# A change to a kernel

A Trainium2 kernel in raw Bass. Each change is traced through the code before it is run; then its result is given, and at the end why.

## The inputs

From the reference program:

~~~python
D_MODEL = 1024
BATCH = 1
SEQ = 256
DEPTH = 2
GRID_W = 64
CTX_LEN = 256
HEAD_DIM = 64
ROPE_THETA = 10000.0
NORM_EPS = 1e-6
Q_BLOCK = 128
ATTN_SCALE = HEAD_DIM ** -0.5
GDN_HEADS = 4
GDN_DK = 64
GDN_DV = 64
GDN_CONV = 5
GDN_CHUNK = 64
GDN_CONV_CH = 2 * GDN_HEADS * GDN_DK + GDN_HEADS * GDN_DV
MLA_HEADS = 4
MLA_Q_RANK = 256
MLA_KV_RANK = 128
MLA_NOPE = 64
MLA_ROPE = 32
MLA_V = 64
MLA_SCALE = (MLA_NOPE + MLA_ROPE) ** -0.5
SWA_HEADS = 4
SWA_KV_HEADS = 2
WINDOW = 128
GQA_HEADS = 4
GQA_KV_HEADS = 2
D_MIX = GDN_HEADS * GDN_DV + MLA_HEADS * MLA_V + SWA_HEADS * HEAD_DIM + GQA_HEADS * HEAD_DIM
IN_SPLITS = (
    GDN_HEADS * GDN_DK, GDN_HEADS * GDN_DK, GDN_HEADS * GDN_DV, GDN_HEADS * GDN_DV,
    2 * GDN_HEADS, 2 * GDN_HEADS,
    MLA_Q_RANK, MLA_KV_RANK, MLA_ROPE,
    SWA_HEADS * HEAD_DIM, SWA_KV_HEADS * HEAD_DIM, SWA_KV_HEADS * HEAD_DIM,
    GQA_HEADS * HEAD_DIM, GQA_KV_HEADS * HEAD_DIM, GQA_KV_HEADS * HEAD_DIM,
)
N_EXPERTS = 64
~~~

The reference program's inputs, by name, type and shape:

~~~text
x: float32 [1, 256, 1024]
c: float32 [1, 1024]
ctx: float32 [1, 256, 1024]
c_ctx: float32 [1024]
w_mod: float32 [2, 1024, 6144]
b_mod: float32 [2, 6144]
norm1_g: float32 [2, 1024]
norm2_g: float32 [2, 1024]
w_in: float32 [2, 1024, 2480]
gdn_conv_w: float32 [2, 5, 768]
gdn_a_log: float32 [2, 2, 4]
gdn_dt_bias: float32 [2, 2, 4]
gdn_norm_g: float32 [2, 64]
mla_qn_g: float32 [2, 256]
mla_kvn_g: float32 [2, 128]
mla_w_uq: float32 [2, 256, 384]
mla_w_ukv: float32 [2, 128, 512]
mla_qk_g: float32 [2, 2, 96]
swa_qk_g: float32 [2, 2, 64]
swa_sink: float32 [2, 4]
gqa_qk_g: float32 [2, 2, 64]
w_out: float32 [2, 1024, 1024]
router_w: float32 [2, 1024, 64]
router_bias: float32 [2, 64]
exp_w_gu: float32 [2, 64, 1024, 768]
exp_w_down: float32 [2, 64, 384, 1024]
shared_w_gu: float32 [2, 1024, 768]
shared_w_down: float32 [2, 384, 1024]
~~~

## The kernel

This version passes the check below. Parts that the changes do not touch are left out, as marked.

~~~python
from contextlib import ExitStack
import numpy as np
import concourse.bass as bass
from concourse import mybir
P = 128
D = 1024
KD = D // P
DEPTH = 2
CTX = 256
SEQ = 256
GRID_W = 64
HEADS = 4
HD = 64
# ... lines 14 to 24 left out
NE = 64
TOPK = 6
CODES = 8
DE = 384
KE = DE // P
# ... lines 30 to 35 stand in the diff
I32 = mybir.dt.int32
U32 = mybir.dt.uint32
ALU = mybir.AluOpType
ACT = mybir.ActivationFunctionType
AX = mybir.AxisListType.X
CONST = {}
# ... lines 42 to 48 left out
N_CONST = _at
NO_CODE = 1 << 20
def rope_table(rot, copies):
    rows = np.repeat(np.arange(SEQ // GRID_W), GRID_W)
    cols = np.tile(np.arange(GRID_W), SEQ // GRID_W)
    axis = rot // 2
# ... lines 55 to 58 left out
def constants():
    a = np.zeros((P, N_CONST), np.float32)
    i, j = np.arange(P)[:, None], np.arange(P)[None, :]
    def put(name, value):
        lo, hi = CONST[name]
# ... lines 64 to 87 left out
    def __init__(self, sem, steps, by=1, start=0):
        self.sem, self.by, self.start = sem, by, start
        self.base = [start + by * sum(steps[:u]) for u in range(len(steps))]
    def at(self, use, n):
        return self.base[use] + n * self.by
def build(nc, x, c, ctx, c_ctx, w_mod, b_mod, norm1_g, norm2_g, w_in, gdn_conv_w, gdn_a_log, gdn_dt_bias,
          gdn_norm_g, mla_qn_g, mla_kvn_g, mla_w_uq, mla_w_ukv, mla_qk_g, swa_qk_g, swa_sink, gqa_qk_g,
          w_out, router_w, router_bias, exp_w_gu, exp_w_down, shared_w_gu, shared_w_down, consts, out):
    with ExitStack() as stack:
        def sb(name, shape, dt=F32):
            return stack.enter_context(nc.sbuf_tensor(name, shape, dt))
        def dram(name, shape, dt=F32):
            return nc.dram_tensor(name, shape, dt, kind="Internal").ap()
        def sig(name, steps, by=1):
            return Signal(stack.enter_context(nc.semaphore(name)), steps, by)
        started = []
        def loop_sig(name, steps, by=1):
            started.append(Signal(stack.enter_context(nc.semaphore(name)), steps, by, start=by))
            return started[-1]
        OUT_TILES = [[0, 1, 2, 3]] * (DEPTH - 1) + [[2, 3]]
        ALL = [0, 1, 2, 3]
        NOUT = [len(t) for t in OUT_TILES]
        ps = [stack.enter_context(nc.psum_tensor(f"bank{i}", [P, 512], F32)) for i in range(8)]
        xs = sb("xs", [P, NT, D])
        hreg = sb("hreg", [P, NT * D])
        htreg = sb("htreg", [P, NT * D])
        modreg = sb("modreg", [P, 6 * D])
        const = sb("const", [P, N_CONST])
        A_WORDS = 27648
        arena = sb("arena", [P, A_WORDS])
        stat = sb("stat", [P, 512])
        def carve(reg, at, *dims, part=P, dt=None):
            n = int(np.prod(dims))
            v = reg[0:part, at:at + n]
            if dt is not None:
                v = v.bitcast(dt)
            names = "abcd"[:len(dims)]
            if len(dims) == 1:
                return v
            return v.rearrange(f"p ({' '.join(names)}) -> p {' '.join(names)}",
                               **{k: d for k, d in zip(names[1:], dims[1:])})
        def K(name, *dims):
            lo, hi = CONST[name]
            return carve(const, lo, *(dims or (hi - lo,)))
        ident = K("ident")
# ... lines 133 to 136 left out
        hT = carve(htreg, 0, KD, NT * P)
# ... lines 138 to 181 left out
        S = carve(arena, 6848 + 1024, HEADS, HD, part=HD)
# ... lines 183 to 208 left out
        wgu = [carve(arena, 9216 * b, KD, 2 * DE) for b in range(2)]
        wdn = [carve(arena, 9216 * b + 6144, KE, D) for b in range(2)]
# ... lines 211 to 213 left out
        onehot = [carve(arena, 384 * i, TOPK, NE) for i in range(NT)]
        ohp = carve(arena, 1536, TOPK, NE)
        scores = carve(arena, 2048, NT, NE)
        sel = carve(arena, 2304, NT, NE)
        mask = carve(arena, 2560, NT, NE)
        pos = carve(arena, 2816, NT, NE)
        top8 = carve(arena, 3072, NT, 8)
        idx8 = carve(arena, 3104, NT, 8, dt=U32)
        idxf = carve(arena, 3136, NT, 8)
        gate = sb("gate", [P, NT, 8])
        gatesum = carve(arena, 3168, NT)
# ... lines 225 to 238 stand in the diff
        hgT = [carve(htreg, 1024 * b, KD, P) for b in range(2)]
        yo = [carve(arena, 22528 + 1024 * b, D) for b in range(RING)]
        sgb = carve(modreg, 2048, DE)
# ... lines 242 to 250 stand in the diff
        U = 2 * DEPTH
        n_norm = [NT if u % 2 == 0 else NOUT[u // 2] for u in range(U)]
        phase_done = sig("phase_done", [1])
        dve_step = stack.enter_context(nc.semaphore("dve_step"))
        pool_go = stack.enter_context(nc.semaphore("pool_go"))
        pool_step = stack.enter_context(nc.semaphore("pool_step"))
# ... lines 257 to 270 left out
        hT_psum = sig("hT_psum", [2 * n for n in n_norm])
# ... lines 272 to 339 left out
        router_psum = sig("router_psum", one)
        sigmoid_ready = sig("sigmoid_ready", one)
        mask_ready = sig("mask_ready", one)
        pos_psum = sig("pos_psum", one)
        nocode_ready = sig("nocode_ready", one)
        lists_cleared = sig("lists_cleared", one, 16)
# ... lines 346 to 353 stand in the diff
        sh_aT_psum = sig("shared_actT_psum", NOUT)
        sh_aT = sig("shared_actT", NOUT)
# ... lines 356 to 383 stand in the diff
        phases = {}
        def phase_end(eng, name):
            n = phases[name] = phases.get(name, 0) + 1
            eng.drain().then_inc(phase_done.sem, 1)
            eng.wait_ge(phase_done.sem, 5 * n)
        def bc(ap, at, n):
            v = ap.unsqueeze(at)
            shape = list(v.shape)
            shape[at] = n
            return v.broadcast_to(shape)
        def heads4(ap, d=HD):
            if len(ap.shape) == 2:
                return ap.rearrange("p (g d) -> p g d", d=d)
# ... lines 397 to 416 stand in the diff
        @block.sync
        def _(sp):
            sp.dma_start(const[:], consts).then_inc(start_loaded.sem, 16)
# ... lines 420 to 452 left out
            for l in LAYERS:
# ... lines 454 to 481 left out
                sp.dma_start(sdn, shared_w_down[l].rearrange("(k p) n -> p k n", p=P)).then_inc(shared_loaded.sem, 16)
                for i, t in enumerate(OUT_TILES[l]):
                    sp.wait_ge(h_ready.sem, h_ready.at(2 * l + 1, i + 1))
# ... lines 485 to 511 stand in the diff
                    load_expert(X, e, b % 2)
                more_slots(sp, l, load_more, ["w"])
                phase_end(sp, "sp")
                for i in range(NOUT[l]):
                    if i >= 2:
                        sp.wait_ge(y_added.sem, y_added.at(l, i - 1))
                    if i == 2 or NOUT[l] == 2 and i == 1:
# ... lines 519 to 523 left out
            for i in range(2):
                sp.dma_start(out[0, tok(i), :], xs[:, 2 + i, :]).then_inc(out_stored.sem, 16)
            sp.wait_ge(out_stored.sem, 32)
        @block.tensor
        def _(pe):
            mm = pe.matmul
# ... lines 530 to 570 left out
            for l in LAYERS:
# ... lines 572 to 592 left out
                for n in range(2 * NT):
                    t, half = divmod(n, 2)
# ... lines 595 to 694 left out
                for s in range(NU[l] + 2):
# ... lines 696 to 709 left out
                    if 0 <= s - 2:
                        u = s - 2
                        _, _, v, nk = unit(u)
# ... lines 713 to 758 left out
                n_t = NOUT[l]
# ... lines 760 to 782 left out
                def slots_transposed(X, n, m, b):
                    pe.wait_ge(X["gathered"][b].sem, X["gathered"][b].at(l, uses(X, n, m) + 1))
                    pe.wait_ge(X["hT"].sem, X["hT"].at(l, n))
                    for k in range(KD):
                        last = pe.transpose(ps[k // 4][:, tok(k % 4)], hg[b][:, tok(k)], ident)
                    last.then_inc(X["hT_psum"].sem, 1)
                def gate_up(X, n, m, b):
                    pe.wait_ge(X["w"][b % 2].sem, X["w"][b % 2].at(l, RING // 2 * m + (b // 2 + 1)))
                    pe.wait_ge(X["hT"].sem, X["hT"].at(l, n + 1))
                    pe.wait_ge(X["act"].sem, X["act"].at(l, n))
                    for half in range(2):
                        for k in range(KD):
                            last = mm(ps[2 + half][:, 0:DE], hgT[b % 2][:, k, :], wgu[b % 2][:, k, DE * half:DE * (half + 1)],
                                      start=(k == 0), stop=(k == KD - 1))
                    last.then_inc(X["gu"].sem, 1)
                def down(X, n, b):
                    pe.wait_ge(X["act"].sem, X["act"].at(l, n + 1))
                    pe.wait_ge(X["aT"].sem, X["aT"].at(l, n))
                    for k in range(KE):
                        last = pe.transpose(ps[6][:, tok(k)], act_[:, tok(k)], ident)
                    last.then_inc(X["aT_psum"].sem, 1)
                    pe.wait_ge(X["aT"].sem, X["aT"].at(l, n + 1))
                    pe.wait_ge(X["y"].sem, X["y"].at(l, 2 * n))
                    for half in range(2):
                        for k in range(KE):
# ... lines 808 to 821 stand in the diff
                    gate_up(X, n, m, b)
                    down(X, n, b)
                more_slots(pe, l, pe_more, ["hT_psum", "gu", "aT_psum", "dn"])
# ... lines 825 to 827 left out
        def _(act):
            fn = act.activation
            act.wait_ge(cond_loaded.sem, 32)
            fn(scol, ccol, ACT.Silu).then_inc(cond_silu.sem, 1)
            phase_end(act, "act")
            def norm(u, tiles):
                for i, t in enumerate(tiles):
                    fn(h[:, t, :], xs[:, t, :], ACT.Square, accum_out=stat[:, i:i + 1]).then_inc(squares_ready.sem, 1)
                act.wait_ge(meansq_ready.sem, meansq_ready.at(u, 1))
                fn(stat[:, 8:8 + len(tiles)], stat[:, 4:4 + len(tiles)], ACT.Sqrt).then_inc(std_ready.sem, 1)
                for i, t in enumerate(tiles):
                    for half in range(2):
                        act.wait_ge(hT_psum.sem, hT_psum.at(u, 2 * i + half + 1))
                        fn(hT[:, 4 * half:4 * half + 4, tok(t)], ps[(2 * i + half) % 4][:].rearrange("p (k n) -> p k n", k=4),
                           ACT.Copy).then_inc(hT_ready.sem, 1)
            for l in LAYERS:
# ... lines 844 to 853 left out
                for n in range(2 * NT):
                    t, half = divmod(n, 2)
# ... lines 856 to 949 left out
                for i, t in enumerate(OUT_TILES[l]):
# ... lines 951 to 953 left out
                    fn(sgb, ps[2 * (i % 2)][:, 0:DE], ACT.Silu).then_inc(sh_silu.sem, 1)
                    act.wait_ge(sh_aT_psum.sem, sh_aT_psum.at(l, i + 1))
                    fn(actT, ps[7][:, 0:DE].rearrange("p (k n) -> p k n", k=KE), ACT.Copy).then_inc(sh_aT.sem, 1)
                    act.wait_ge(sh_dn.sem, sh_dn.at(l, i + 1))
                    fn(acc[:, t, 0:512], ps[4][:], ACT.Copy).then_inc(sh_y.sem, 1)
                phase_end(act, "act")
                def act_expert(X, l, r, e, n, m, b):
                    act.wait_ge(X["gu"].sem, X["gu"].at(l, n + 1))
                    act.wait_ge(X["act"].sem, X["act"].at(l, n))
                    fn(sgb, ps[2][:, 0:DE], ACT.Silu).then_inc(X["silu"].sem, 1)
                    act.wait_ge(X["aT_psum"].sem, X["aT_psum"].at(l, n + 1))
                    act.wait_ge(X["dn"].sem, X["dn"].at(l, n))
                    fn(actT, ps[6][:, 0:DE].rearrange("p (k n) -> p k n", k=KE), ACT.Copy).then_inc(X["aT"].sem, 1)
# ... lines 967 to 975 stand in the diff
                phase_end(act, "act")
        @block.vector
        def _(dve):
            count = [0]
            def link(ins):
                count[0] += 1
                ins.then_inc(dve_step, 1)
                dve.wait_ge(dve_step, count[0])
            tt, ts, stt, red = dve.tensor_tensor, dve.tensor_scalar, dve.scalar_tensor_tensor, dve.tensor_reduce
# ... lines 985 to 1013 left out
            for l in LAYERS:
# ... lines 1015 to 1018 left out
                for ct in range(6):
# ... lines 1020 to 1022 left out
                    for j in range(1, CONV):
                        ins = stt(o, conv_in[:, ct, :, j:j + CTX], convw[:, ct, j:j + 1], o, ALU.mult, ALU.add)
# ... lines 1025 to 1051 left out
                for b in range(NB):
# ... lines 1053 to 1061 left out
                    def done(ins):
                        ins.then_inc(g_dve.sem, 1)
                    bank = lambda i: ps[i][:].rearrange("p (h j) -> p h j", h=HEADS)
                    half = lambda i, at=0: ps[i][:, at:at + HEADS * HD].rearrange("p (h j) -> p h j", h=HEADS)
# ... lines 1066 to 1081 left out
                    dve.wait_ge(g_pe.sem, g_pe.after(l, b, "aT"))
# ... lines 1083 to 1218 left out
                n_t = NOUT[l]
# ... lines 1220 to 1225 left out
                for i in range(n_t):
                    link(tt(onehot[i], bc(K("experts"), 1, TOPK), bc(idxf[:, i, 0:TOPK], 2, NE), ALU.is_equal))
                    link(red(mask[:, i, :], onehot[i].rearrange("p k e -> p e k"), AX, ALU.add))
                    link(tt(ohp, onehot[i], bc(scores[:, i, :], 1, TOPK), ALU.mult))
                    link(red(gate[:, i, 0:TOPK], ohp, AX, ALU.add))
                dve.nop().then_inc(mask_ready.sem, 1)
                link(red(gatesum[:, 0:n_t], gate[:, 0:n_t, 0:TOPK], AX, ALU.add))
                link(dve.reciprocal(gatesum[:, 0:n_t], gatesum[:, 0:n_t]))
                link(stt(gate[:, 0:n_t, 0:TOPK], gate[:, 0:n_t, 0:TOPK], ROUTED, bc(gatesum[:, 0:n_t], 2, TOPK),
# ... lines 1235 to 1247 stand in the diff
                        dve.wait_ge(sh_aT_psum.sem, sh_aT_psum.at(l, i))
# ... lines 1249 to 1256 stand in the diff
                    dve.wait_ge(X["hT_psum"].sem, X["hT_psum"].at(l, n + 1))
                    dve.tensor_copy(hgT[b % 2][:, 0:4, :], ps[0][:].rearrange("p (k n) -> p k n", k=4))
                    dve.tensor_copy(hgT[b % 2][:, 4:8, :], ps[1][:].rearrange("p (k n) -> p k n", k=4)).then_inc(X["hT"].sem, 1)
                def times_up(X, n):
                    dve.wait_ge(X["silu"].sem, X["silu"].at(l, n + 1))
                    dve.wait_ge(X["aT_psum"].sem, X["aT_psum"].at(l, n))
                    tt(act_, sgb, ps[3][:, 0:DE], ALU.mult).then_inc(X["act"].sem, 1)
                def y_copied(X, n, m, b):
# ... lines 1265 to 1277 stand in the diff
                    times_up(X, n)
                    y_copied(X, n, m, b)
                more_slots(dve, l, dve_more, ["hT", "act", "y"])
                phase_end(dve, "dve")
                for i, t in enumerate(OUT_TILES[l]):
                    dve.wait_ge(yrow_loaded[i % 2].sem, yrow_loaded[i % 2].at(l, i // 2 + 1))
                    for k in range(TOPK):
                        ins = stt(acc[:, t, :], yrow[i % 2][:, k, :], gate[:, i, k:k + 1], acc[:, t, :], ALU.mult, ALU.add)
                        if k < TOPK - 1:
                            link(ins)
                        else:
                            ins.then_inc(y_added.sem, 1)
# ... lines 1290 to 1294 left out
        def _(pool):
# ... lines 1296 to 1299 left out
            rows_bound = pool.to_reg(NT * P - 1)
            codes_bound = pool.to_reg(NT * P * CODES - 1)
            phase_end(pool, "pool")
            for l in LAYERS:
                phase_end(pool, "pool")
                pool.memset(conv_in[:, :, :, 0:2], 0.0).then_inc(pads_ready.sem, 1)
                pool.memset(conv_in[:, :, :, CTX + 2:CTX + 4], 0.0).then_inc(pads_ready.sem, 1)
                for _ in range(7):
                    phase_end(pool, "pool")
# ... lines 1309 to 1315 stand in the diff
                pool.wait_ge(lists_cleared.sem, lists_cleared.at(l, 1))
                pool.wait_ge(addr_ready.sem, addr_ready.at(l, 1))
                for i in range(n_t):
                    for k in range(TOPK):
                        pool.indirect_dma_start(out=list_d, out_offset=bass.IndirectOffsetOnAxis(ap=addr[:, i, k:k + 1], axis=0),
                                                in_=code[:, i, k:k + 1], in_offset=None).then_inc(listed.sem, 16)
                phase_end(pool, "pool")
                def waited():
                    pool.sem_inc(pool_go, 1)
                def rows_in(b, signal):
                    pool.indirect_dma_start(out=hg[b], out_offset=None, in_=h_d,
                                            in_offset=bass.IndirectOffsetOnAxis(ap=gidx[:, b, :], axis=0),
                                            bounds_check=rows_bound, oob_is_err=False).then_inc(signal.sem, 16)
                def rows_out(b, signal):
                    pool.indirect_dma_start(out=y_d, out_offset=bass.IndirectOffsetOnAxis(ap=sidx[:, b, :], axis=0),
                                            in_=yo[b], in_offset=None, bounds_check=codes_bound, oob_is_err=False
                                            ).then_inc(signal.sem, 16)
                def gather(X, r, e, n, m, b, free):
                    pool.wait_ge(X["hT_psum"].sem, X["hT_psum"].at(l, free))
                    pool.wait_ge(X["gathered"][b].sem, X["gathered"][b].at(l, uses(X, n, m)))
                    waited()
                    pool.tensor_copy(gidx[:, b, :], lsg[:, r, bass.ds(e, 1)]).then_inc(X["g_idx"].sem, 1)
                    pool.wait_ge(X["g_idx"].sem, X["g_idx"].at(l, n + 1))
                    waited()
                    rows_in(b, X["gathered"][b])
                def scatter(X, r, e, n, m, b):
                    pool.wait_ge(X["scattered"][b].sem, X["scattered"][b].at(l, uses(X, n, m)))
                    waited()
                    pool.tensor_copy(sidx[:, b, :], lst[:, r, bass.ds(e, 1)]).then_inc(X["s_idx"].sem, 1)
                    pool.wait_ge(X["s_idx"].sem, X["s_idx"].at(l, n + 1))
# ... lines 1346 to 1374 stand in the diff
                    scatter(X, r, e, n, m, b)
                more_slots(pool, l, pool_more, ["g_idx", "s_idx"])
                phase_end(pool, "pool")
                phase_end(pool, "pool")
_INS = ["x", "c", "ctx", "c_ctx", "w_mod", "b_mod", "norm1_g", "norm2_g", "w_in", "gdn_conv_w", "gdn_a_log",
        "gdn_dt_bias", "gdn_norm_g", "mla_qn_g", "mla_kvn_g", "mla_w_uq", "mla_w_ukv", "mla_qk_g", "swa_qk_g", "swa_sink",
        "gqa_qk_g", "w_out", "router_w", "router_bias", "exp_w_gu", "exp_w_down", "shared_w_gu", "shared_w_down"]
def kernel(**inputs):
# ... lines 1383 to 1386 left out
    for name in _INS:
        a = np.ascontiguousarray(inputs[name])
        arrays[f"in_{name}"] = a
        args.append(nc.dram_tensor(f"in_{name}", a.shape, mybir.dt.from_np(a.dtype), kind="ExternalInput").ap())
    arrays["consts"] = constants()
    args.append(nc.dram_tensor("consts", [P, N_CONST], F32, kind="ExternalInput").ap())
    args.append(nc.dram_tensor("out_0", [1, SEQ, D], F32, kind="ExternalOutput").ap())
# ... lines 1394 to 1396 left out
~~~

## The check

Each version is built for the chip and then run in the instruction-level simulator with its race detector on. The run must end, and the outputs must be finite and agree with the reference within bounds. A version can fail by a data race, a semaphore race, a deadlock, NaN or inf, wrong values, a read of memory that it has not written, or a refusal by the build. The simulator fills memory that was never written with NaN and refuses most reads of bytes that still belong to an earlier tile.

## Change 1, to the kernel above

~~~diff
--- before.py
+++ after.py
@@ -30,6 +30,14 @@
 ROUTED = 2.5
 NT = 4
 MIX = 1024
+HALF = P // 2
+WHOLE = (16, 4)
+UNITS = tuple((NE + w) // 2 for w in WHOLE)
+CHUNK = 3072
+SLOTS = 9
+FIRST_SLOT = 3
+LIST1 = P * max(UNITS)
+LIST2 = NT * P * NE
 C_Z, C_A, C_B, C_MQ, C_MKV, C_MKR = 0, 256, 264, 272, 528, 656
 C_SQ, C_SV, C_GQ, C_GV = 688, 1072, 1200, 1584
 F32 = mybir.dt.float32
@@ -225,14 +233,26 @@
         posk = carve(arena, 3200, NT, 8)
         addr = carve(arena, 3232, NT, 8, dt=U32)
         code = carve(arena, 3264, NT, 8, dt=U32)
-        nocode = carve(arena, 3328, 4 * NE, dt=U32)
-        cntmax = carve(arena, 3600, 8)
+        nocode = carve(arena, 3328, (LIST1 + LIST2) // P, dt=U32)
+        cntmax = carve(arena, 3632, 8)
+        cnt = carve(arena, 3648, NE)
+        key = carve(arena, 3712, NE)
+        rank = carve(arena, 3776, NE)
+        base = carve(arena, 3840, NE)
+        cap = carve(arena, 3904, NE)
+        adr = carve(arena, 3968, NT, NE)
+        adr2 = carve(arena, 4224, NT, NE)
+        over = carve(arena, 4480, NT, NE)
+        left = carve(arena, 4736, NE)
+        next8 = carve(arena, 4800, 8)
+        beats = carve(arena, 4864, NE, NE)
         maxcnt = sb("maxcnt", [1, 8], I32)
         RING = 4
-        AHEAD = RING - 1
-        NL = NE + AHEAD + 1
-        lst = sb("lst", [P, NT, NL], U32)
-        lsg = sb("lsg", [P, NT, NL], U32)
+        eid = sb("eid", [P, NE], U32)
+        lst1 = sb("lst1", [P, max(UNITS)], U32)
+        lsg1 = sb("lsg1", [P, max(UNITS)], U32)
+        lst = sb("lst", [P, NT, NE], U32)
+        lsg = sb("lsg", [P, NT, NE], U32)
         gidx = sb("gidx", [P, RING, 1], U32)
         sidx = sb("sidx", [P, RING, 1], U32)
         hg = [carve(arena, 18432 + 1024 * b, D) for b in range(RING)]
@@ -242,9 +262,14 @@
         act_ = carve(modreg, 2048 + DE, DE)
         actT = carve(modreg, 2048 + 2 * DE, KE, P)
         yrow = [carve(arena, 6144 * b, TOPK, D) for b in range(2)]
+        chunk = [carve(arena, CHUNK * i, CHUNK) for i in range(SLOTS)]
+        up4 = [c.rearrange("p (k n) -> p k n", k=4) for c in chunk]
+        dn3 = [c.rearrange("p (k n) -> p k n", k=KE) for c in chunk]
+        slots = [carve(htreg, 2048 + 1024 * b, D) for b in range(2)]
+        outs = [carve(modreg, 1024 * b, D) for b in range(2)]
         mod_d = dram("mod_d", [DEPTH, 2, 6 * D])
         h_d = dram("h_d", [NT * P, D])
-        list_d = dram("list_d", [NT * P * NE, 1], U32)
+        list_d = dram("list_d", [LIST1 + LIST2, 1], U32)
         y_d = dram("y_d", [NT * P * CODES, D])
         LAYERS = range(DEPTH)
         one = [1] * DEPTH
@@ -346,8 +371,7 @@
         code_ready = sig("code_ready", one)
         addr_ready = sig("addr_ready", one)
         listed = sig("listed", [TOPK * n for n in NOUT], 16)
-        tail_ready = sig("tail_ready", one)
-        lists_loaded = sig("lists_loaded", one, 16)
+        lists_loaded = sig("lists_loaded", [2] * DEPTH, 16)
         sh_gu = sig("shared_gu_psum", NOUT)
         sh_silu = sig("shared_silu", NOUT)
         sh_act = sig("shared_act", NOUT)
@@ -356,28 +380,53 @@
         sh_dn = sig("shared_down_psum", NOUT)
         sh_y = sig("shared_y", [2 * n for n in NOUT])
         R = NOUT
+        def work(l):
+            whole = [(u, (u,)) for u in range(WHOLE[l])]
+            paired = [(u, (u, u + UNITS[l] - WHOLE[l])) for u in range(WHOLE[l], UNITS[l])]
+            order = []
+            for i in range(len(paired)):
+                order.append(paired[i])
+                while whole and (len(order) - i) * len(paired) <= (i + 1) * WHOLE[l]:
+                    order.append(whole.pop(0))
+            return order + whole
+        WORK = [work(l) for l in LAYERS]
+        NW = [len(w) for w in WORK]
+        PARTS = ("lo", "hi", "down")
+        CHUNKS = [[(n, part, j) for n, (_, ranks) in enumerate(WORK[l]) for part in PARTS for j in range(len(ranks))]
+                  for l in LAYERS]
+        SLOT_OF = [{c: (i + FIRST_SLOT) % SLOTS for i, c in enumerate(CHUNKS[l])} for l in LAYERS]
+        in_slot = lambda l, q: [c for c in CHUNKS[l] if SLOT_OF[l][c] == q]
+        SEQ_OF = [{c: n for q in range(SLOTS) for n, c in enumerate(in_slot(l, q))} for l in LAYERS]
+        chunk_loaded = [sig(f"chunk_loaded{q}", [len(in_slot(l, q)) for l in LAYERS], 16) for q in range(SLOTS)]
+        sorted_ready = sig("sorted_ready", one)
+        lo_used = sig("lo_used", NW)
+        slotT_psum = sig("slotT_psum", NW)
+        slotT = sig("slotT", NW)
+        gu_psum = sig("gu_psum", NW)
+        gate_silu = sig("gate_silu", NW)
+        unit_act = sig("unit_act", NW)
+        actT_psum = sig("actT_psum", NW)
+        actT_ready = sig("actT_ready", NW)
+        down_psum = sig("down_psum", NW)
+        unit_y = sig("unit_y", [2 * n for n in NW])
+        gathered = [sig(f"gathered{b}", [(n + 1 - b) // 2 for n in NW], 16) for b in range(2)]
+        scattered = [sig(f"scattered{b}", [(n + 1 - b) // 2 for n in NW], 16) for b in range(2)]
         EX = {}
-        for kind, steps, extra in (("first", [NE] * DEPTH, 1), ("more", [NE * (r - 1) for r in R], 0)):
-            more = [s + extra for s in steps]
-            asked = [s + AHEAD * extra for s in steps]
-            EX[kind] = dict(
-                w=[loop_sig(f"{kind}_weights_loaded{b}", [s // 2 for s in steps], 32) for b in range(2)],
-                g_idx=loop_sig(f"{kind}_gather_idx", asked), hT_psum=loop_sig(f"{kind}_slotT_psum", more),
-                hT=loop_sig(f"{kind}_slotT", more), gu=loop_sig(f"{kind}_gu_psum", steps),
-                silu=loop_sig(f"{kind}_silu", steps), act=loop_sig(f"{kind}_act", steps),
-                aT_psum=loop_sig(f"{kind}_actT_psum", steps), aT=loop_sig(f"{kind}_actT", steps),
-                dn=loop_sig(f"{kind}_down_psum", steps), y=loop_sig(f"{kind}_y", [2 * s for s in steps]),
-                s_idx=loop_sig(f"{kind}_scatter_idx", steps), serial=False)
-        EX["first"]["gathered"] = [loop_sig(f"first_gathered{b}", [(NE + AHEAD + RING - 1 - b) // RING] * DEPTH, 16)
-                                   for b in range(RING)]
-        EX["first"]["scattered"] = [loop_sig(f"first_scattered{b}", [NE // RING] * DEPTH, 16) for b in range(RING)]
+        steps = [NE * r for r in R]
+        more = dict(
+            w=[loop_sig(f"more_weights_loaded{b}", [s // 2 for s in steps], 32) for b in range(2)],
+            g_idx=loop_sig("more_gather_idx", steps), hT_psum=loop_sig("more_slotT_psum", steps),
+            hT=loop_sig("more_slotT", steps), gu=loop_sig("more_gu_psum", steps),
+            silu=loop_sig("more_silu", steps), act=loop_sig("more_act", steps),
+            aT_psum=loop_sig("more_actT_psum", steps), aT=loop_sig("more_actT", steps),
+            dn=loop_sig("more_down_psum", steps), y=loop_sig("more_y", [2 * s for s in steps]),
+            s_idx=loop_sig("more_scatter_idx", steps))
         for l in LAYERS:
-            steps = [NE * (r - 1) * (j == l) for j, r in enumerate(R)]
-            EX[f"more{l}"] = dict(EX["more"], serial=True, gathered=[loop_sig(f"more{l}_gathered", steps, 16)] * RING,
-                                  scattered=[loop_sig(f"more{l}_scattered", steps, 16)] * RING)
-        del EX["more"]
+            own = [NE * r * (j == l) for j, r in enumerate(R)]
+            EX[f"more{l}"] = dict(more, gathered=[loop_sig(f"more{l}_gathered", own, 16)] * RING,
+                                  scattered=[loop_sig(f"more{l}_scattered", own, 16)] * RING)
         def uses(X, n, m):
-            return n if X["serial"] else m
+            return n
         yrow_loaded = [sig(f"yrow_loaded{b}", [n // 2 for n in NOUT], 16) for b in range(2)]
         y_added = sig("y_added", NOUT)
         out_stored = sig("out_stored", [2], 16)
@@ -397,20 +446,20 @@
             return ap.rearrange("p t (g d) -> p t g d", d=d)
         tok = lambda t: slice(t * P, (t + 1) * P)
         def more_slots(eng, l, body, gives):
-            big = eng.value_load(maxcnt[0:1, 0:1], min_val=0, max_val=NT * P)
+            big = eng.value_load(maxcnt[0:1, 0:1], min_val=0, max_val=NT * P + P)
             with eng.If(big > P):
-                with eng.Fori(1, R[l]) as r:
+                with eng.Fori(0, R[l]) as r:
                     with eng.Fori(0, NE // RING) as i:
                         for b in range(RING):
-                            body(EX[f"more{l}"], l, r, RING * i + b, r * NE + RING * i + (b - NE),
-                                 r * (NE // RING) + i - NE // RING, b)
+                            body(EX[f"more{l}"], l, r, RING * i + b, r * NE + RING * i + b,
+                                 r * (NE // RING) + i, b)
                 if eng is nc.gpsimd:
                     done = EX[f"more{l}"]["scattered"][0]
-                    eng.wait_ge(done.sem, done.at(l, NE * (R[l] - 1)))
+                    eng.wait_ge(done.sem, done.at(l, NE * R[l]))
             with eng.Else():
                 for name in gives:
                     for one_of in EX[f"more{l}"][name] if name == "w" else [EX[f"more{l}"][name]]:
-                        steps = NE * (R[l] - 1) * (2 if name == "y" else 1) // (2 if name == "w" else 1)
+                        steps = NE * R[l] * (2 if name == "y" else 1) // (2 if name == "w" else 1)
                         eng.sem_inc(one_of.sem, (steps // 2 if name == "y" else steps) * one_of.by)
             eng.nop()
         block = stack.enter_context(nc.Block())
@@ -485,27 +534,43 @@
                     sp.dma_start(h_d[tok(i), :], h[:, t, :]).then_inc(h_stored.sem, 16)
                 sp.wait_ge(h_stored.sem, h_stored.at(l, NOUT[l]))
                 phase_end(sp, "sp")
-                X = EX["first"]
-                sp.dma_start(wgu[1], exp_w_gu[l, 1].rearrange("(k p) n -> p k n", p=P)).then_inc(X["w"][1].sem, 16)
-                for b in range(2):
-                    sp.dma_start(wdn[b], exp_w_down[l, b].rearrange("(k p) n -> p k n", p=P)).then_inc(X["w"][b].sem, 16)
                 sp.wait_ge(nocode_ready.sem, nocode_ready.at(l, 1))
                 sp.dma_start(list_d.rearrange("(p a) b -> p (a b)", p=P), nocode).then_inc(lists_cleared.sem, 16)
-                sp.wait_ge(listed.sem, listed.at(l, TOPK * NOUT[l]))
-                sp.dma_start(lst[:, 0:R[l], 0:NE], list_d.rearrange("(r s e) b -> s r (e b)", s=P, e=NE)[:, 0:R[l], :]
-                             ).then_inc(lists_loaded.sem, 16)
-                phase_end(sp, "sp")
                 def load_expert(X, e, b):
                     sp.dma_start(wgu[b], exp_w_gu[l, bass.ds(e, 1)].rearrange("e (k p) n -> p (e k) n", p=P)
                                  ).then_inc(X["w"][b].sem, 16)
                     sp.dma_start(wdn[b], exp_w_down[l, bass.ds(e, 1)].rearrange("e (k p) n -> p (e k) n", p=P)
                                  ).then_inc(X["w"][b].sem, 16)
-                X = EX["first"]
-                sp.dma_start(wgu[0], exp_w_gu[l, 0].rearrange("(k p) n -> p k n", p=P)).then_inc(X["w"][0].sem, 16)
-                with sp.Fori(1, NE // 2) as i:
-                    for b in range(2):
-                        sp.wait_ge(X["dn"].sem, X["dn"].at(l, 2 * i + (b - 1)))
-                        load_expert(X, 2 * i + b, b)
+                def load_chunk(c, experts):
+                    n, part, j = c
+                    q = SLOT_OF[l][c]
+                    if part == "down":
+                        src = exp_w_down[l, bass.ds(experts[j], 1)].rearrange("e (k p) n -> p (e k) n", p=P)
+                        dst = dn3[q]
+                    else:
+                        k0 = 4 * P * PARTS.index(part)
+                        src = exp_w_gu[l, bass.ds(experts[j], 1), k0:k0 + 4 * P].rearrange("e (k p) n -> p (e k) n", p=P)
+                        dst = up4[q]
+                    sp.dma_start(dst, src).then_inc(chunk_loaded[q].sem, 16)
+                free_by = {"lo": lo_used, "hi": gu_psum, "down": down_psum}
+                sp.wait_ge(sorted_ready.sem, sorted_ready.at(l, 1))
+                loaded = 0
+                for n, (_, ranks) in enumerate(WORK[l]):
+                    experts = [sp.value_load(eid[0:1, r:r + 1], min_val=0, max_val=NE - 1) for r in ranks]
+                    for part in PARTS:
+                        for j in range(len(ranks)):
+                            if loaded == SLOTS - FIRST_SLOT - 3:
+                                sp.wait_ge(listed.sem, listed.at(l, TOPK * NOUT[l]))
+                                sp.dma_start(lst1[:, 0:UNITS[l]], list_d[0:P * UNITS[l]].rearrange("(s u) b -> s (u b)", s=P)
+                                             ).then_inc(lists_loaded.sem, 16)
+                                sp.dma_start(lst[:, 0:R[l], :], list_d[LIST1:LIST1 + LIST2].rearrange(
+                                    "(r s e) b -> s r (e b)", s=P, e=NE)[:, 0:R[l], :]).then_inc(lists_loaded.sem, 16)
+                                phase_end(sp, "sp")
+                            if loaded >= SLOTS:
+                                m, was, _ = CHUNKS[l][loaded - SLOTS]
+                                sp.wait_ge(free_by[was].sem, free_by[was].at(l, m + 1))
+                            load_chunk((n, part, j), experts)
+                            loaded += 1
                 phase_end(sp, "sp")
                 def load_more(X, l, r, e, n, m, b):
                     sp.wait_ge(X["dn"].sem, X["dn"].at(l, n))
@@ -808,14 +873,56 @@
                             last = mm(ps[4 + half][:], actT[:, k, :], wdn[b % 2][:, k, 512 * half:512 * half + 512],
                                       start=(k == 0), stop=(k == KE - 1))
                     last.then_inc(X["dn"].sem, 1)
-                X = EX["first"]
-                slots_transposed(X, 0, 0, 0)
-                with pe.Fori(0, NE // RING) as i:
-                    for b in range(RING):
-                        n = RING * i + b
-                        gate_up(X, n, i, b)
-                        slots_transposed(X, RING * i + (b + 1), i + (b + 1) // RING, (b + 1) % RING)
-                        down(X, n, b)
+                def rows_of(n):
+                    return [slice(0, P)] if len(WORK[l][n][1]) == 1 else [slice(0, HALF), slice(HALF, P)]
+                def weights(n, part):
+                    qs = [SLOT_OF[l][n, part, j] for j in range(len(WORK[l][n][1]))]
+                    for j, q in enumerate(qs):
+                        pe.wait_ge(chunk_loaded[q].sem, chunk_loaded[q].at(l, SEQ_OF[l][n, part, j] + 1))
+                    return qs
+                def unit_transposed(n):
+                    pe.wait_ge(gathered[n % 2].sem, gathered[n % 2].at(l, n // 2 + 1))
+                    if n:
+                        pe.wait_ge(slotT.sem, slotT.at(l, n))
+                    for k in range(KD):
+                        last = pe.transpose(ps[k // 4][:, tok(k % 4)], slots[n % 2][:, tok(k)], ident)
+                    last.then_inc(slotT_psum.sem, 1)
+                def unit_up(n):
+                    pe.wait_ge(slotT.sem, slotT.at(l, n + 1))
+                    if n:
+                        pe.wait_ge(unit_act.sem, unit_act.at(l, n))
+                    for part in PARTS[:2]:
+                        qs = weights(n, part)
+                        for i in range(4):
+                            k = 4 * PARTS.index(part) + i
+                            for half in range(2):
+                                for rows, q in zip(rows_of(n), qs):
+                                    last = mm(ps[2 + half][rows, 0:DE], hgT[n % 2][:, k, rows], up4[q][:, i, DE * half:DE * (half + 1)],
+                                              start=(k == 0), stop=(k == KD - 1))
+                        last.then_inc((lo_used if part == "lo" else gu_psum).sem, 1)
+                def unit_down(n):
+                    pe.wait_ge(unit_act.sem, unit_act.at(l, n + 1))
+                    if n:
+                        pe.wait_ge(actT_ready.sem, actT_ready.at(l, n))
+                    for k in range(KE):
+                        last = pe.transpose(ps[6][:, tok(k)], act_[:, tok(k)], ident)
+                    last.then_inc(actT_psum.sem, 1)
+                    qs = weights(n, "down")
+                    pe.wait_ge(actT_ready.sem, actT_ready.at(l, n + 1))
+                    if n:
+                        pe.wait_ge(unit_y.sem, unit_y.at(l, 2 * n))
+                    for k in range(KE):
+                        for half in range(2):
+                            for rows, q in zip(rows_of(n), qs):
+                                last = mm(ps[4 + half][rows, :], actT[:, k, rows], dn3[q][:, k, 512 * half:512 * half + 512],
+                                          start=(k == 0), stop=(k == KE - 1))
+                    last.then_inc(down_psum.sem, 1)
+                unit_transposed(0)
+                for n in range(NW[l]):
+                    unit_up(n)
+                    if n + 1 < NW[l]:
+                        unit_transposed(n + 1)
+                    unit_down(n)
                 phase_end(pe, "pe")
                 def pe_more(X, l, r, e, n, m, b):
                     slots_transposed(X, n, m, b)
@@ -967,9 +1074,19 @@
                     act.wait_ge(X["dn"].sem, X["dn"].at(l, n + 1))
                     act.wait_ge(X["scattered"][b].sem, X["scattered"][b].at(l, uses(X, n, m)))
                     fn(yo[b][:, 0:512], ps[4][:], ACT.Copy).then_inc(X["y"].sem, 1)
-                with act.Fori(0, NE // RING) as i:
-                    for b in range(RING):
-                        act_expert(EX["first"], l, 0, None, RING * i + b, i, b)
+                for n in range(NW[l]):
+                    act.wait_ge(gu_psum.sem, gu_psum.at(l, n + 1))
+                    if n:
+                        act.wait_ge(unit_act.sem, unit_act.at(l, n))
+                    fn(sgb, ps[2][:, 0:DE], ACT.Silu).then_inc(gate_silu.sem, 1)
+                    act.wait_ge(actT_psum.sem, actT_psum.at(l, n + 1))
+                    if n:
+                        act.wait_ge(down_psum.sem, down_psum.at(l, n))
+                    fn(actT, ps[6][:, 0:DE].rearrange("p (k n) -> p k n", k=KE), ACT.Copy).then_inc(actT_ready.sem, 1)
+                    act.wait_ge(down_psum.sem, down_psum.at(l, n + 1))
+                    if n >= 2:
+                        act.wait_ge(scattered[n % 2].sem, scattered[n % 2].at(l, n // 2))
+                    fn(outs[n % 2][:, 0:512], ps[4][:], ACT.Copy).then_inc(unit_y.sem, 1)
                 phase_end(act, "act")
                 more_slots(act, l, act_expert, ["silu", "aT", "y"])
                 phase_end(act, "act")
@@ -1235,13 +1352,39 @@
                          ALU.mult, ALU.mult))
                 dve.wait_ge(pos_psum.sem, pos_psum.at(l, 1))
                 link(dve.tensor_copy(pos[:, 0:n_t, :], ps[6][:, 0:n_t * NE].rearrange("p (t e) -> p t e", e=NE)))
-                link(red(cntmax[:, 0:1], ps[6][:, n_t * NE:(n_t + 1) * NE], AX, ALU.max))
-                link(dve.tensor_copy(maxcnt[0:1, 0:1], cntmax[0:1, 0:1]))
+                link(dve.tensor_copy(cnt, ps[6][:, n_t * NE:(n_t + 1) * NE]))
+                link(stt(key, cnt, float(NE), K("experts"), ALU.mult, ALU.subtract))
+                src = key
+                for j in range(NE // 8):
+                    link(dve.max(out=next8, in_=src))
+                    ins = dve.max_index(out=eid[:, 8 * j:8 * j + 8], in_max=next8, in_values=src)
+                    if j == NE // 8 - 1:
+                        ins.then_inc(sorted_ready.sem, 1)
+                    else:
+                        link(ins)
+                        link(dve.match_replace(out=left, in_to_replace=next8, in_values=src, imm_value=-1e9))
+                        src = left
+                link(tt(beats, bc(key, 1, NE), bc(key, 2, NE), ALU.is_gt))
+                link(red(rank, beats, AX, ALU.add))
+                link(ts(base, rank, float(UNITS[l]), float(HALF * UNITS[l] - UNITS[l] + WHOLE[l]), ALU.is_ge, ALU.mult))
+                link(tt(base, base, rank, ALU.add))
+                link(ts(cap, rank, float(WHOLE[l]), float(HALF), ALU.is_lt, ALU.mult))
+                link(ts(cap, cap, float(HALF), None, ALU.add))
+                link(tt(cnt, cnt, cap, ALU.subtract))
+                link(red(cntmax[:, 0:1], cnt, AX, ALU.max))
+                link(ts(cntmax[:, 1:2], cntmax[:, 0:1], float(P), None, ALU.add))
+                link(dve.tensor_copy(maxcnt[0:1, 0:1], cntmax[0:1, 1:2]))
+                nt_ = slice(0, n_t)
+                link(stt(adr[:, nt_, :], pos[:, nt_, :], float(UNITS[l]), bc(base, 1, n_t), ALU.mult, ALU.add))
+                link(stt(adr2[:, nt_, :], pos[:, nt_, :], float(NE), bc(K("experts"), 1, n_t), ALU.mult, ALU.add))
+                link(tt(over[:, nt_, :], pos[:, nt_, :], bc(cap, 1, n_t), ALU.is_ge))
+                link(stt(adr2[:, nt_, :], adr2[:, nt_, :], float(LIST1), adr[:, nt_, :], ALU.add, ALU.subtract))
+                link(tt(adr2[:, nt_, :], adr2[:, nt_, :], over[:, nt_, :], ALU.mult))
+                link(tt(adr[:, nt_, :], adr[:, nt_, :], adr2[:, nt_, :], ALU.add))
                 for i in range(n_t):
-                    link(tt(ohp, onehot[i], bc(pos[:, i, :], 1, TOPK), ALU.mult))
+                    link(tt(ohp, onehot[i], bc(adr[:, i, :], 1, TOPK), ALU.mult))
                     link(red(posk[:, i, 0:TOPK], ohp, AX, ALU.add))
-                stt(addr[:, 0:n_t, 0:TOPK], posk[:, 0:n_t, 0:TOPK], float(NE), idxf[:, 0:n_t, 0:TOPK], ALU.mult, ALU.add
-                    ).then_inc(addr_ready.sem, 1)
+                dve.tensor_copy(addr[:, 0:n_t, 0:TOPK], posk[:, 0:n_t, 0:TOPK]).then_inc(addr_ready.sem, 1)
                 for i, t in enumerate(OUT_TILES[l]):
                     dve.wait_ge(sh_silu.sem, sh_silu.at(l, i + 1))
                     if i:
@@ -1249,8 +1392,8 @@
                     tt(act_, sgb, ps[2 * (i % 2) + 1][:, 0:DE], ALU.mult).then_inc(sh_act.sem, 1)
                     dve.wait_ge(sh_dn.sem, sh_dn.at(l, i + 1))
                     dve.tensor_copy(acc[:, t, 512:1024], ps[5][:]).then_inc(sh_y.sem, 1)
-                dve.wait_ge(lists_loaded.sem, lists_loaded.at(l, 1))
-                dve.wait_ge(tail_ready.sem, tail_ready.at(l, 1))
+                dve.wait_ge(lists_loaded.sem, lists_loaded.at(l, 2))
+                ts(lsg1[:, 0:UNITS[l]], lst1[:, 0:UNITS[l]], 3, None, ALU.logical_shift_right)
                 ts(lsg[:, 0:R[l], :], lst[:, 0:R[l], :], 3, None, ALU.logical_shift_right)
                 phase_end(dve, "dve")
                 def slots_copied(X, n, b):
@@ -1265,13 +1408,22 @@
                     dve.wait_ge(X["dn"].sem, X["dn"].at(l, n + 1))
                     dve.wait_ge(X["scattered"][b].sem, X["scattered"][b].at(l, uses(X, n, m)))
                     dve.tensor_copy(yo[b][:, 512:1024], ps[5][:]).then_inc(X["y"].sem, 1)
-                X = EX["first"]
-                slots_copied(X, 0, 0)
-                with dve.Fori(0, NE // RING) as i:
-                    for b in range(RING):
-                        times_up(X, RING * i + b)
-                        slots_copied(X, RING * i + (b + 1), b + 1)
-                        y_copied(X, RING * i + b, i, b)
+                def unit_copied(n):
+                    dve.wait_ge(slotT_psum.sem, slotT_psum.at(l, n + 1))
+                    dve.tensor_copy(hgT[n % 2][:, 0:4, :], ps[0][:].rearrange("p (k n) -> p k n", k=4))
+                    dve.tensor_copy(hgT[n % 2][:, 4:8, :], ps[1][:].rearrange("p (k n) -> p k n", k=4)).then_inc(slotT.sem, 1)
+                unit_copied(0)
+                for n in range(NW[l]):
+                    dve.wait_ge(gate_silu.sem, gate_silu.at(l, n + 1))
+                    if n:
+                        dve.wait_ge(actT_psum.sem, actT_psum.at(l, n))
+                    tt(act_, sgb, ps[3][:, 0:DE], ALU.mult).then_inc(unit_act.sem, 1)
+                    if n + 1 < NW[l]:
+                        unit_copied(n + 1)
+                    dve.wait_ge(down_psum.sem, down_psum.at(l, n + 1))
+                    if n >= 2:
+                        dve.wait_ge(scattered[n % 2].sem, scattered[n % 2].at(l, n // 2))
+                    dve.tensor_copy(outs[n % 2][:, 512:1024], ps[5][:]).then_inc(unit_y.sem, 1)
                 phase_end(dve, "dve")
                 def dve_more(X, l, r, e, n, m, b):
                     slots_copied(X, n, b)
@@ -1309,7 +1461,6 @@
                 phase_end(pool, "pool")
                 n_t = NOUT[l]
                 pool.memset(nocode, NO_CODE).then_inc(nocode_ready.sem, 1)
-                pool.memset(lst[:, 0:R[l], NE:NL], NO_CODE).then_inc(tail_ready.sem, 1)
                 pool.iota(code[:, 0:n_t, :], pattern=[[P * CODES, n_t], [1, CODES]], base=0, channel_multiplier=CODES
                           ).then_inc(code_ready.sem, 1)
                 pool.wait_ge(code_ready.sem, code_ready.at(l, 1))
@@ -1346,29 +1497,37 @@
                     pool.wait_ge(X["y"].sem, X["y"].at(l, 2 * n + 2))
                     waited()
                     rows_out(b, X["scattered"][b])
-                X = EX["first"]
-                for b in range(RING):
-                    pool.memset(hg[b], 0.0).then_inc(pool_step, 1)
-                    pool.memset(yo[b], 0.0).then_inc(pool_step, 1)
-                pool.memset(gidx[:], NO_CODE).then_inc(pool_step, 1)
-                pool.memset(sidx[:], NO_CODE).then_inc(pool_step, 1)
-                pool.wait_ge(pool_step, (2 * RING + 2) * (l + 1))
                 if l == 0:
+                    pool.memset(gidx[:], NO_CODE).then_inc(pool_step, 1)
+                    pool.memset(sidx[:], NO_CODE).then_inc(pool_step, 1)
+                    pool.wait_ge(pool_step, 2)
                     for Y in EX.values():
-                        for b in range(1 if Y["serial"] else RING):
-                            rows_in(b, Y["gathered"][b])
-                            pool.wait_ge(Y["gathered"][b].sem, 16)
-                            rows_out(b, Y["scattered"][b])
-                            pool.wait_ge(Y["scattered"][b].sem, 16)
-                for n in range(AHEAD):
-                    gather(X, 0, n, n, 0, n, 0)
-                with pool.Fori(0, NE // RING) as i:
-                    for b in range(RING):
-                        e = RING * i + (b + AHEAD)
-                        gather(X, 0, e, e, i + (b + AHEAD) // RING, (b + AHEAD) % RING, RING * i + b)
-                        scatter(X, 0, RING * i + b, RING * i + b, i, b)
-                for b in range(RING):
-                    pool.wait_ge(X["scattered"][b].sem, X["scattered"][b].at(l, NE // RING))
+                        rows_in(0, Y["gathered"][0])
+                        pool.wait_ge(Y["gathered"][0].sem, 16)
+                        rows_out(0, Y["scattered"][0])
+                        pool.wait_ge(Y["scattered"][0].sem, 16)
+                def unit_in(n):
+                    u = WORK[l][n][0]
+                    pool.indirect_dma_start(out=slots[n % 2], out_offset=None, in_=h_d,
+                                            in_offset=bass.IndirectOffsetOnAxis(ap=lsg1[:, u:u + 1], axis=0),
+                                            bounds_check=rows_bound, oob_is_err=False).then_inc(gathered[n % 2].sem, 16)
+                def unit_out(n):
+                    u = WORK[l][n][0]
+                    pool.indirect_dma_start(out=y_d, out_offset=bass.IndirectOffsetOnAxis(ap=lst1[:, u:u + 1], axis=0),
+                                            in_=outs[n % 2], in_offset=None, bounds_check=codes_bound, oob_is_err=False
+                                            ).then_inc(scattered[n % 2].sem, 16)
+                for n in range(2):
+                    unit_in(n)
+                for n in range(NW[l]):
+                    if n + 2 < NW[l]:
+                        pool.wait_ge(slotT_psum.sem, slotT_psum.at(l, n + 1))
+                        waited()
+                        unit_in(n + 2)
+                    pool.wait_ge(unit_y.sem, unit_y.at(l, 2 * n + 2))
+                    waited()
+                    unit_out(n)
+                for b in range(2):
+                    pool.wait_ge(scattered[b].sem, scattered[b].at(l, (NW[l] + 1 - b) // 2))
                 phase_end(pool, "pool")
                 def pool_more(X, l, r, e, n, m, b):
                     gather(X, r, e, n, m, b, n)
~~~

### Trace

1. Hunks in order.
 - Constants: `WHOLE = (16, 4)`, so `UNITS` = (40, 34); `LIST1` = 5120, `LIST2` = 32768.
 - Arena scratch from 3328 to 8960; new `eid`, `lst1`, `lsg1`; `lst`/`lsg` lose their tail columns.
 - `chunk` slots tile the arena; `slots` lie in htreg, `outs` in modreg; `list_d` grows.
 - Semaphores: the "first" set and `tail_ready` go; `chunk_loaded0..8`, `sorted_ready` and the unit signals come.
 - `more_slots` counts rounds from 0.
 - SP loads chunks; PE, ACT and DVE run units; DVE sorts experts and forms addresses; Pool gathers and scatters units, and its priming shrinks.

2. Does the scratch overlap itself? `nocode` is 37888/128 = 296 words, 3328..3624; `cntmax` 3632, `cnt` 3648..3712, `key`, `rank`, `base`, `cap` to 3968, `adr`, `adr2`, `over` to 4736, `left` to 4800, `next8` to 4808, `beats` 4864 + 4096 = 8960. All are disjoint and below 9216. Lines 211 to 213 are left out, so any other tenant of 3608..6144 cannot be seen.

3. Do the chunks fit? 9 * 3072 = 27648 = `A_WORDS`. The first goes to slot 3 (9216). Before the lists phase ends, SP issues chunks 0, 1 and 2 into slots 3, 4, 5, words 9216..18432. The old code filled that span too (`wgu[1]`, `wdn[1]`) in the same phase. Chunk 3 goes to slot 6 (18432) after `phase_end(sp, "sp")`, chunk 6 to slot 0, where the routing scratch is then dead.

4. Work order, layer 0: 24 pairs and 16 whole units. i=0 gives the pair (16, 40); 24 <= 16 fails. i=1 appends a pair, 24 <= 32 holds, and a whole unit follows. Pairs are (u, u+24) to (39, 63). Layer 1 pairs run from (4, 34) to (33, 63). Every rank appears once.

5. Does the address agree with the list? For rank 40 in layer 0, `base` = 40 + 64*40 - 40 + 16 = 2576 = 64*40 + 16: partition 64, unit 16. For rank 39, `base` = 39. `lst1` is read as `"(s u) b -> s (u b)"` with u = 40, which matches. Overflow is `LIST1 + pos*64 + e`, read as `(r s e)`. The largest, 37887, is exact in fp32.

6. Sorting: `key = cnt*64 - e` is distinct and exact. Eight trips take eight indices each; `left` is replaced in place after the first. `beats[a,b] = key[b] > key[a]`, so `rank` agrees with the sort. Every step is linked, and the last `max_index` raises `sorted_ready`, which SP awaits before `value_load(eid...)`. The matmuls that put `cnt` on every partition are left out, but the old code already read `ps[6][:, n_t*NE:...]` on all 128.

7. Can SP and PE deadlock? `loaded == 3` falls inside unit 0, between hi0 and hi1. SP has already issued the list clear, and `listed` needs only Pool and DVE's `addr_ready`. At loaded = 9 SP waits for chunk 0, a "lo" of unit 0: `lo_used` at 1, raised by PE after chunks 0 and 1. In a middle trip each reuse waits for a unit already wholly queued. No cycle is found, and SP's phase count stays the same.

8. PE half rows: output partitions 0:64 and 64:128 of banks 2, 3 with `start` at k = 0. The Trainium skill's PSUM page says the clear covers only the quadrants written, so the two experts' groups in one bank do not disturb each other. Column start 64 is a legal tile position.

9. Unit buffers: `slots[n%2]` is refilled for n+2 after `slotT_psum` n+1. `hgT[(n+1)%2]` is rewritten after `slotT_psum` n+2, issued behind `unit_up(n)`; the skill's TensorE page says matmuls complete in program order, which closes the read by `unit_up(n-1)`. `act_` waits `actT_psum`, `actT` waits `down_psum`, banks 4 and 5 wait `unit_y` 2n. `outs[n%2]` waits `scattered` n//2 on both writers. Last trip: 20 scatters per buffer in layer 0, the count awaited.

10. Are skipped rows of `slots` ever unwritten? Words 2048..4095 of htreg held `hT`, written by layer 0's norms, so they are finite. `outs` is written whole before each scatter.

11. `lists_loaded` at 2 means both DMAs at 16 each, so the shared count is complete. The waits on `tail_ready` went with its memset.

12. More path: with no overflow, the largest `cnt - cap` plus 128 is at most 128 and Else runs, giving `NE * R[l]` steps; the first trip's counts now start at n = 0. These match `own` and `steps`.

13. Next, the priming on Pool at l == 0. It follows Pool's `phase_end`, the one that SP passes at loaded == 3: `rows_in(0, Y["gathered"][0])`, then `rows_out(0, Y["scattered"][0])`, for `more0` and `more1`. `rows_in` names `hg[0]`, `carve(arena, 18432, D)`, words 18432..19456. `rows_out` names `yo[0]`, words 22528..23552.

14. Who else touches those words then? SP, past the same phase end, at once issues `load_chunk` for chunk 3 into slot 6, 18432..21504, and chunk 4 into slot 7, 21504..24576. Slot 6 contains `hg[0]`; slot 7 contains `yo[0]`. In the old code the expert weights stopped at 18432.

15. Is there an order? SP has no wait before chunks 3 to 8 (`if loaded >= SLOTS` starts at 9). Pool waits only on `pool_step` and on its own gather and scatter semaphores. `phase_done` was already passed by both. So the DMA that writes `hg[0]` and SP's write of slot 6 are unordered, as are the read of `yo[0]` and SP's write of slot 7. The skill's DMA page says nothing orders DMAs across engines except the completion semaphore.

16. Does the priming move bytes? `gidx` and `sidx` are all `NO_CODE` = 1048576, over `rows_bound` 511 and `codes_bound` 4095, with `oob_is_err=False`. No row moves, so no value goes wrong. Whether the detector charges the declared operand or only the rows moved is not stated by the Trainium skill. The old memsets of `hg` and `yo` just before, now removed, had made both operands written.

17. Weighing: addresses, counts, banks and the chunk ring close. The remaining fault is the unordered pair at the start of layer 0's unit phase, a write of `hg[0]` against chunk 3 and a read of `yo[0]` against chunk 4. It is present on every schedule by declared operands, and harmless only if skipped rows do not count. The forecast is a data race there; a pass remains quite possible.

Verdict before the run: it fails with a data race (chance of passing: 46 in 100).

### Result

The version failed with a data race.

~~~text
RaceCondition: Single-core race (core 0)
WRITE(arena) without proper synchronization with prior op WRITE(arena) that updates chunk_loaded6 to 16, but this WRITE only waited on chunk_loaded6 >= 0. Both are SDMA packets (numbered per (queue, engine) ring, over the whole run, in the order their producers registered them): prior is packets on HWDGE queue of SP (qSPDynamicHW) engines 0,1,2,3,4,5,6,7,8,9,10,11,12,13,14,15 (#92 on engine 0); current is packets on SWDGE queue 0 (qPoolDynamic) engines 0,1,2,3,4,5,6,7,8,9,10,11,12,13,14,15 (#24 on engine 0): different DMA queues, and nothing but a waited semaphore orders packets across queues. [cut]
Prior Instruction I-235 :  SP DMACopy out=[dt.float32@arena_set+18432:[[27648, 128], [768, 4], [1, 768]], R64[SP_bcreg0_lo:SP_bcreg0_hi]] in=[dt.float32@in_exp_w_gu_set:R[SP_tmp_233][[768, 128], [98304, 4], [1, 768]], R64[SP_bcreg0_lo:SP_bcreg0_hi]] queue=qSPDynamicHW mode=Copy oob_is_err=True cce_op=AluOpType.bypass single_packet=False ant_dge_precooked=True  update:S[chunk_loaded6]+=16
Current Instruction I-20116 :  PL DMACopy wait:S[pool_step]>=2 out=[dt.float32@arena_set+18432:[[27648, 128], [1, 1024]]] in=[dt.float32@h_d_set:[[1024, 512], [1, 1024]], dt.uint32@gidx_set:[[4, 128], [1, 1]], R[Pool_val_511_20008]] queue=qPoolDynamic mode=Copy oob_is_err=False cce_op=AluOpType.bypass single_packet=False ant_dge_precooked=False  update:S[more0_gathered]+=16
~~~

## Trying a fix

Steps 14 and 15 found it. I-235 is SP's `load_chunk` of chunk 3 into slot 6, `arena` from 18432, raising `chunk_loaded6` to 16. I-20116 is Pool's priming `rows_in(0, ...)`, declaring 1024 words at 18432 after `pool_step` 2 alone. The `yo[0]` read against chunk 4 is the same slip.

~~~diff
--- before.py
+++ after.py
@@ -1503,7 +1503,11 @@
                     pool.wait_ge(pool_step, 2)
                     for Y in EX.values():
-                        rows_in(0, Y["gathered"][0])
+                        pool.indirect_dma_start(out=slots[0], out_offset=None, in_=h_d,
+                                                in_offset=bass.IndirectOffsetOnAxis(ap=gidx[:, 0, :], axis=0),
+                                                bounds_check=rows_bound, oob_is_err=False).then_inc(Y["gathered"][0].sem, 16)
                         pool.wait_ge(Y["gathered"][0].sem, 16)
-                        rows_out(0, Y["scattered"][0])
+                        pool.indirect_dma_start(out=y_d, out_offset=bass.IndirectOffsetOnAxis(ap=sidx[:, 0, :], axis=0),
+                                                in_=slots[0], in_offset=None, bounds_check=codes_bound, oob_is_err=False
+                                                ).then_inc(Y["scattered"][0].sem, 16)
                         pool.wait_ge(Y["scattered"][0].sem, 16)
                 def unit_in(n):
~~~

Both priming DMAs now name `slots[0]`, htreg words 2048 to 3071, which no chunk touches. Layer 0's `hT` wrote them, the phase end orders that use, and each priming DMA is awaited before the next one and before `unit_in(0)`. All semaphore counts stay. `hgT` ends at word 2048. The remaining risk is a second fault in the new unit phase or its half-row matmuls, which the early race hid; the recounted waits there close. Chance of passing: 77 in 100.

The patched version passed the check.

The pass bears out that the priming's use of the chunks' words was the fault; the patched version was not run on a chip. The patch takes both operands out of those words, so the overlap is gone whether or not out-of-bounds rows are skipped: the priming keeps its indices, waits and counts, and gives up no overlap and no part of the change. The run did not test the moved read alone. That the phase end orders every earlier use of these htreg words rests partly on left-out lines, such as those of the shared expert on PE. SP could instead wait for the priming before chunk 3, at the price of holding its loads back.

## Why change 1 failed

The rule is the one that the message states and the Trainium skill's DMA page supports: two DMAs on different queues are not ordered by themselves, and a waited completion semaphore orders them. Before the change no semaphore was needed here, because the expert weights ended at word 18432 and no expert weight load reached `hg` or `yo`.

On a chip the priming's indices are all `NO_CODE`, above both bounds, with `oob_is_err=False`. If such rows are skipped, as the kernel's use of that code intends, no byte moves and only the checker objects; no printed page states the skip, so harm is unlikely but not settled.

The trace in hindsight. The trace's forecast was right, and steps 13 to 15 decided it. The doubt in step 16 is settled for the detector: it charged the declared 1024-word operand although every index is out of bounds. The second pair of step 14 is not in the message, and the patched version moves that read to `slots[0]` as well. Step 6 leans partly on left-out lines, the matmuls that fill `ps[6]`, and says so; step 2 says so of the scratch.

To carry over. When a buffer is re-carved over a wider span, list every remaining user of the old views in that phase, start-up DMAs meant to move no rows included, and for each either find the waited semaphore that orders it against the new writers or move it off their words.
